# A change to a kernel

A Trainium2 kernel in raw Bass. Each change is traced through the code before it is run; then its result is given, and at the end why.

## The inputs

From the reference program:

~~~python
D_MODEL = 1024
BATCH = 1
SEQ = 256
DEPTH = 1
HEAD_DIM = 64
N_FOX_HEADS = 8
N_DSA_HEADS = 8
N_IDX_HEADS = 4
IDX_DIM = 64
TOPK_MAX = 256
Q_BLOCK = 128
N_BUCKETS = 32
MAX_DISTANCE = 128
D_FF = 4 * D_MODEL
EPS = 1e-6
FOX_W = N_FOX_HEADS * HEAD_DIM
DSA_W = N_DSA_HEADS * HEAD_DIM
SPLIT_SIZES = [
    FOX_W, FOX_W, FOX_W,
    N_FOX_HEADS,
    DSA_W, DSA_W, DSA_W,
    N_IDX_HEADS * IDX_DIM,
    IDX_DIM,
    N_IDX_HEADS,
    D_MODEL, D_MODEL,
]
D_IN = int(sum(SPLIT_SIZES))
SPLIT_POINTS = [int(v) for v in np.cumsum(SPLIT_SIZES)[:-1]]
DEPTH_2 = 2
CHUNK = 64
MEM_LEN = 256
N_A_LAYERS = DEPTH_2 // 2
N_B_LAYERS = DEPTH_2 - N_A_LAYERS
MEM_HEADS = 4
MEM_HEAD_DIM = 64
MEM_W = MEM_HEADS * MEM_HEAD_DIM
MAIN_W = D_MODEL - MEM_W
CONV_W = MAIN_W
CONV_K = 3
DIFF_HEAD_DIM = 64
DIFF_HEADS = MAIN_W // (2 * DIFF_HEAD_DIM)
DIFF_QK = DIFF_HEADS * DIFF_HEAD_DIM
ROPE_DIM = DIFF_HEAD_DIM // 4
ROPE_THETA = 500000.0
D_FF_2 = 4 * D_MODEL
SUBLN_EPS = 1e-5
def setup_inputs(seed=0):
    out = dict(first_inputs(seed))
    for name, value in second_inputs(seed + 1).items():
        if name != "x":
            out[name + "_2"] = value
    return out
def setup_inputs(seed=0):
    import zlib
    import numpy as np
    out = dict(_drawn_inputs(seed))
    spreads = {}
    factors = {'g_norm1': 3.106,
     'b_forget': 4.674,
     'g_norm2': 2.995,
     'norm_mlp_2': 4.221,
     'b_q_norm_2': 8.0,
     'b_lam_2': 3.909,
     'b_subln_2': 8.0,
     'kv_norm_2': 6.675,
     'k_norm_2': 8.0,
     'mem_norm_2': 8.0,
     'mem_q_norm_2': 8.0,
     'mem_k_norm_2': 8.0}
    for name, (base, spread) in spreads.items():
        noise = np.random.default_rng([zlib.crc32(name.encode()), seed]).standard_normal(out[name].shape)
        drawn = base * np.exp(spread * noise) if base else spread * noise
        out[name] = __import__('jax').numpy.asarray(drawn.astype(out[name].dtype))
    for name, factor in factors.items():
        out[name] = (out[name] * factor).astype(out[name].dtype)
    return out
~~~

## The kernel

This version passes the check below. Parts that the changes do not touch are left out, as marked.

~~~python
from contextlib import ExitStack
import numpy as np
import concourse.bass as bass
from concourse import mybir
F32 = mybir.dt.float32
F32R = mybir.dt.float32r
ALU = mybir.AluOpType
ACT = mybir.ActivationFunctionType
AX = mybir.AxisListType
P = 128
T = 256
TT = T // P
D = 1024
KT = D // P
# ... lines 15 to 33 left out
V_C, V_ADA, V_G1, V_G2, V_GF, V_MIX, V_MLP, V_KV, V_MEM = 0, 8, 56, 64, 72, 80, 96, 112, 120
V_CONV, V_SUBLN, V_BQ, V_K, V_MQ, V_MK = 128, 146, 147, 148, 149, 151
V_COLUMNS = 153
RING = 4
# ... lines 38 to 42 left out
ADA_FIRST = 8
def plan_loads():
    order = [("w", 0), ("a", 0), ("w", 1), ("a", 1), ("a", 2), ("w", 2)] + [("a", a) for a in range(3, ADA_FIRST)]
    order += [("w", 3), ("w", 4)]
    a = ADA_FIRST
    for n in range(5, N_UNITS):
        order.append(("w", n))
        if a < ADA_UNITS and n % 5 != 4:
            order.append(("a", a))
            a += 1
    return order
def plan_units(w):
    units = []
    def n_unit(name, src, col, user, pieces=None):
        cols = src.rearrange("(k p) n -> p k n", p=P)
        pieces = pieces or [(0, col, 256)]
        units.append(("N", name, [(at, cols[:, :, c:c + width]) for at, c, width in pieces], user))
    def k_unit(name, src, row, col, user=None):
        rows = src[row:row + 512, col:col + 512].rearrange("(k p) n -> p k n", p=P)
        units.append(("K", name, [(0, rows)], user))
# ... lines 63 to 70 stand in the diff
    for l in range(2):
        n_unit(f"mem{l}.k", w["w_mem_kv"][l], 0, "a")
        n_unit(f"mem{l}.v", w["w_mem_kv"][l], MEM_W, "a")
    w_in = w["w_in"]
    n_unit("idx.k", w_in, 0, "a", [(0, C_KI, 64), (64, C_KI, 128), (192, C_F, 64)])
    n_unit("idx.q", w_in, C_QI, "a")
    for c in (C_QF, C_KF, C_VF):
        n_unit("fox", w_in, c, "a")
        n_unit("fox", w_in, c + 256, "a")
    for i in range(4):
        n_unit("gate.fox", w_in, C_GF + 256 * i, "a")
# ... lines 82 to 94 left out
    for c, user in ((MAIN_W, "a"), (2 * MAIN_W, "v"), (0, "v")):
# ... lines 96 to 123 left out
J_MEM, J_H1, J_FOX, J_DSA, J_MERGED, J_H2, J_MLP0 = 0, 4, 8, 10, 12, 16, 20
J_H4, J_YM0, J_CONV, J_H5, J_MLP1 = 36, 40, 41, 44, 48
J_KV, J_MIX1, J_YM1, J_DIFF, J_H7, J_MLP2 = 64, 68, 72, 73, 76, 80
G_FOX, G_DSA, G_M0, G_M1 = 0, 4, 8, 10
class Count:
    def __init__(self):
        self.n, self.turn, self.per = 0, None, 0
    def up(self, k=1):
# ... lines 132 to 137 left out
        self.turn, self.per, self.entered = turn, per, self.n
# ... lines 139 to 141 left out
        self.turn = None
def host_tables():
    t = np.arange(P)
    ident = np.eye(P, dtype=np.float32)
# ... lines 146 to 149 left out
    consts = np.concatenate([ident, ones, heads2, causal], 1)
    chunks = np.concatenate([chunk, np.zeros((P, P), np.float32), chunk], 1)
    half = 8
# ... lines 153 to 171 left out
    return {"consts": consts, "chunks": chunks, "rope": rope, "buckets": buckets}
def two_blocks(nc, x, mem, w, vectors, tables, out):
    units = plan_units(w)
    assert len(units) == N_UNITS
    loads = plan_loads()
    slot_of, value_of, slot_count = {}, {}, [0] * RING
    for i, (kind, n) in enumerate(loads):
# ... lines 179 to 192 stand in the diff
    power_no = {name: i for i, name in enumerate(POWERS)}
    spread_no = {name: i for i, name in enumerate(SPREAD)}
    root_at, root_columns = {}, 0
    for name in POWERS:
        root_at[name] = root_columns
        root_columns += 2 if name.startswith("sum") else 8
    qk_no = {name: i for i, name in enumerate(QK_NORMS)}
    rope_no = {name: i for i, name in enumerate(ROPES)}
    ctx = ExitStack()
    with ctx:
        def sb(name, shape, dt=F32):
            return ctx.enter_context(nc.sbuf_tensor(name, shape, dt))
        def sem(name):
            return ctx.enter_context(nc.semaphore(name))
        w_raw = sb("w_raw", [P, RING, 2048])
# ... lines 208 to 215 stand in the diff
        qk = sb("qk", [P, 8, T])
        v_tok = sb("v_tok", [P, TT, 512])
        big = sb("big", [P, 16, T])
        head_bias = sb("head_bias", [P, HEADS, 384])
        idx = sb("idx", [P, 384])
        probs = sb("probs", [P, 2, 512])
        probsT = sb("probsT", [P, 2, 512])
        y_tok = sb("y_tok", [P, TT, 512])
        mem_k = sb("mem_k", [P, 2, 2, T])
        mem_v = sb("mem_v", [P, 2, TT, MEM_W])
        consts = sb("consts", [P, 4 * P])
        vec = sb("vec", [P, V_COLUMNS])
        ada = sb("ada", [P, 48])
        gs = sb("gs", [P, 2, KT])
# ... lines 230 to 237 left out
        ident, ones, heads2, causal = (consts[:, i * P:i * P + P] for i in range(4))
# ... lines 239 to 252 left out
        head_ones = heads2.rearrange("p (h d) -> p h d", d=HD)[:, :, 0]
        S_WI, S_MAX, S_NMAX, S_SUM, S_INV, S_DOT, S_LAM, S_NLAM = 8, 16, 20, 24, 32, 36, 38, 40
        S_DMAX, S_DNMAX, S_DSUM, S_DINV, S_OSS, S_ORSTD = 44, 52, 60, 68, 76, 80
        bank = [ctx.enter_context(nc.psum_tensor(f"bank{i}", [P, 512], F32)) for i in range(8)]
        lin, acc, ps_ada, ps_misc = bank[0:2], bank[2:6], bank[6], bank[7]
        SKEW = 384 + 1
        bias_dram = nc.dram_tensor("bias_rows", (HEADS, P * SKEW), F32, kind="Internal").ap()
        raw_full = [sem(f"raw_full{s}") for s in range(RING)]
# ... lines 261 to 267 stand in the diff
        vec_ready, sq_summed = sem("vec_ready"), sem("sq_summed")
        ada_used, ada_copied, ada_vector, ada_scaled, ada_part_sum = (sem(s) for s in (
            "ada_used", "ada_copied", "ada_vector", "ada_scaled", "ada_part_sum"))
        ada_done, ada_ready = sem("ada_done"), sem("ada_ready")
        xt_ready, sq_ready, sq_used, root_ready, spread_full, spread_read = (sem(s) for s in (
            "xt_ready", "sq_ready", "sq_used", "root_ready", "spread_full", "spread_read"))
        qk_normed, rope_cos, rope_done = (sem(s) for s in ("qk_normed", "rope_cos", "rope_done"))
        f_in, f_exp, f_ln, f_ready, sel_ready, f_bc, f_copied, fox_bias = (sem(s) for s in (
            "f_in", "f_exp", "f_ln", "f_ready", "sel_ready", "f_bc", "f_copied", "fox_bias"))
        idx_mm, idx_relu, idx_added, picked, dsa_bias = (sem(s) for s in (
            "idx_mm", "idx_relu", "idx_added", "picked", "dsa_bias"))
        score_mm, score_max, exp_done, turned, turned_copied, y_turned, y_copied = (sem(s) for s in (
            "score_mm", "score_max", "exp_done", "turned", "turned_copied", "y_turned", "y_copied"))
        branch_done, half_done = sem("branch_done"), sem("half_done")
        lam_dots, lam_exp = sem("lam_dots"), sem("lam_exp")
        d_score, d_max, d_exp, mixed, d_turned, d_copied, o_copied, o_sq, o_var, o_rstd, o_scaled = (sem(s) for s in (
            "d_score", "d_max", "d_exp", "mixed", "d_turned", "d_copied", "o_copied", "o_sq", "o_var", "o_rstd", "o_scaled"))
        CAUSAL_BLOCKS, CAUSAL_SPAN = [(0, 0, 0), (1, 0, 128), (1, 1, 256)], [(0, 128), (128, 384)]
# ... lines 286 to 289 left out
        def _(sp):
# ... lines 291 to 296 left out
            def slot_free(kind, n):
# ... lines 298 to 301 left out
                if kind == "w":
                    sp.wait_ge(lo_w, m + 1)
# ... lines 304 to 311 left out
            def load_ada(a):
                slot_free("a", a)
                s = slot_of["a", a]
                cols = w["w_ada"].rearrange("(k p) n -> p k n", p=P)[:, :, 256 * a:256 * a + 256]
                sp.dma_start(w_raw[:, s, :].rearrange("p (k n) -> p k n", k=KT), cols).then_inc(raw_full[s], 16)
# ... lines 317 to 319 left out
            def load_mlp(n0, up, down):
# ... lines 321 to 324 left out
                with sp.Fori(0, MLP_LOOPS) as turn:
                    for k in range(BODY):
                        n = n0 + 6 + k
                        is_up = k % 4 < 2
# ... lines 329 to 331 left out
                        sp.wait_ge(lo_w, free)
                        if is_up:
                            sp.dma_start(slot_view(n, 0, 256), up_cols[:, :, bass.ds(at, 256)])\
                                .then_inc(raw_full[n % RING], 16)
                        else:
                            c0 = 512 * (k % 2)
                            sp.dma_start(w_raw[:, n % RING, :].rearrange("p (j k n) -> p j k n", j=1, k=4),
                                         down_rows[:, bass.ds(at, 1), :, c0:c0 + 512]).then_inc(raw_full[n % RING], 16)
                for n in range(n0 + 30, n0 + 32):
                    load_unit(n)
            sp.dma_start(consts[:, :], tables["consts"]).then_inc(consts_in, 16)
            for half in range(2):
                sp.dma_start(memT[:, 4 * half:4 * half + 4, :], mem[:, 4 * half:4 * half + 4, :]).then_inc(mem_in[half], 16)
            sp.dma_start(vec[:, :], tables["vec"]).then_inc(vec_in, 16)
# ... lines 346 to 376 left out
        @block.tensor
        def _(pe):
            pairs = Count()
            def mm(dst, lhsT, rhs, start, stop):
                return pe.matmul(dst, lhsT, rhs, start=start, stop=stop, skip_group_check=True)
            def into_misc(name):
                if misc_no[name]:
# ... lines 384 to 391 stand in the diff
                banks = banks or [lin[lin_bank[n]]]
                kts, nts = (KT, 2) if units[n][0] == "N" else (4, 4)
                wh = w_hi[:, n % RING, :].rearrange("p (k n) -> p k n", k=kts)
                wl = w_lo[:, n % RING, :].rearrange("p (k n) -> p k n", k=kts)
                order = [(kt, nt) for kt in range(kts) for nt in range(nts)]
                if bank_order:
                    order = [(kt, 2 * b + i) for b in range(nts // 2) for kt in range(kts) for i in range(2)]
                steps = [(kt, nt, i) for kt, nt in order for i in range(3)]
                if job is not None:
                    steps = [(kt, nt, i) for kt, nt in order for i in (0, 2)] + [(kt, nt, 1) for kt, nt in order]
                parts, started = ((wh, hi), (wh, lo), (wl, hi)), set()
                for at, (kt, nt, i) in enumerate(steps):
                    if job is not None and kt % 2 == 0 and nt == 0 and i != 2:
                        pe.wait_ge(fresh_lo if i == 1 else fresh_hi, job + kt // 2 + 1)
                    a, b = parts[i]
                    bank_no = nt // 2
                    last = mm(banks[bank_no][:, (nt % 2) * T:(nt % 2) * T + T], a[:, kt, nt * P:nt * P + P],
                              b[:, first_tile + kt, :], start and bank_no not in started,
                              all(n != nt for _, n, _ in steps[at + 1:]))
                    started.add(bank_no)
                    if bank_order and kt == kts - 1 and nt == 1 and i == 2:
                        last.then_inc(half_done, 1)
                last.then_inc(unit_done, 1)
            def part(n, pair, hi, lo, first=False, last=False, products="hl"):
                wh, wl = (t[:, n % RING, :].rearrange("p (k n) -> p k n", k=KT) for t in (w_hi, w_lo))
# ... lines 417 to 423 left out
                if last:
                    ins.then_inc(unit_done, 1)
            def product_two(n, hi, lo, pairs, early=0):
                start_unit(n, None)
                for at, (pair, job) in enumerate(pairs[:early]):
                    pe.wait_ge(fresh_hi, job + 1)
                    part(n, pair, hi, lo, first=at == 0, products="h")
                for at, (pair, job) in enumerate(pairs[:early]):
                    if at == 0:
                        start_unit(n + 1, None)
                    part(n + 1, pair, hi, lo, first=at == 0, products="h")
                for at, (pair, job) in enumerate(pairs):
                    if at < early:
                        continue
                    pe.wait_ge(fresh_hi, job + 1)
                    for m in range(2):
                        if at == 0 and m == 1:
                            start_unit(n + 1, None)
                        part(n + m, pair, hi, lo, first=at == 0, products="h")
                for m in range(2):
                    for at, (pair, job) in enumerate(pairs):
                        pe.wait_ge(fresh_lo, job + 1)
# ... lines 446 to 451 stand in the diff
                wl = w_lo[:, n % RING, :].rearrange("p (k n) -> p k n", k=KT)
                for kt in range(KT):
                    for tt in range(TT):
                        for i, (a, b) in enumerate(((hi, wh), (lo, wh), (hi, wl))):
                            last = mm(lin[lin_bank[n]][:, tt * T:tt * T + T], a[:, kt, tt * P:tt * P + P], b[:, kt, :],
                                      kt == 0 and tt == 0 and i == 0, kt == KT - 1 and i == 2)
                last.then_inc(unit_done, 1)
            def ada_row_unit(j):
                slot = slot_of["a", 2 * j]
                tiles = w_raw[:, slot, :].rearrange("p (k n) -> p k n", k=KT)
# ... lines 462 to 486 left out
            def spread_sum(s, bank):
                name = f"sum{s}"
                pe.wait_ge(root_ready, power_no[name] + 1)
                if bank is ps_ada:
                    pe.wait_ge(spread_read, spread_no[name])
                for tt in range(TT):
                    at = root_at[name] + tt
                    last = mm(bank[:, tt * P:tt * P + P], root[:, at:at + 1].to_broadcast([P, P]), ident, True, True)
                last.then_inc(spread_full, 1)
            def qk_squares(name, n):
                into_misc("qk." + name)
                pe.wait_ge(evac_a, evac_value[n])
# ... lines 499 to 515 left out
            def rotate(name, src):
                into_misc("rope." + name)
                pe.wait_ge(qk_normed, qk_no["qk." + name] + 1)
                mm(ps_misc[:, :], perm, src, True, True).then_inc(misc_full, 1)
# ... lines 520 to 535 left out
            def attention(name, n_pairs, q_tile, k_tile, values, blocks, span, filler):
                scores(q_tile(0), k_tile(0), span)
                for g in range(n_pairs):
# ... lines 539 to 551 left out
                    for odd in range(2):
                        pe.wait_ge(turned_copied, 2 * G + odd + 1)
                        for tt in range(TT):
                            mine = [(s, c0) for t, s, c0 in blocks if t == tt]
                            for i, (s, c0) in enumerate(mine):
                                at = (2 * odd + tt) * HD
                                last = mm(ps_misc[:, at:at + HD], probsT[:, odd, c0:c0 + P], values(2 * g + odd, s),
                                          i == 0, i == len(mine) - 1)
                    last.then_inc(misc_full, 1)
            def finish_stream(n, hi, lo, s):
                product(n + 2, hi, lo)
                add_squares(s, 0)
                add_squares(s, 1)
                product(n + 3, hi, lo)
# ... lines 566 to 571 stand in the diff
            pe.wait_ge(vec_ready, 1)
            product(0, u_hi, u_lo, job=J_MEM)
            ada_row_unit(0)
            for q in range(4):
                add_squares(1, q)
            product_tok(1, u_hi, u_lo)
            qk_squares("mem0", 0)
            spread_sum(1, acc[3])
# ... lines 580 to 582 left out
            mm(ps_misc[0:HEADS, 0:384], rel[0:33, :], buckets[0:33, :], True, True).then_inc(misc_full, 1)
# ... lines 584 to 593 left out
            for n in range(N_IDX, N_GF):
# ... lines 595 to 603 left out
                if n == 5:
                    into_misc("wi")
                    pe.wait_ge(evac_a, evac_value[4])
# ... lines 607 to 609 left out
                if n == 6:
                    pe.wait_ge(evac_a, evac_value[5])
# ... lines 612 to 631 left out
            pe.wait_ge(evac_a, evac_value[11])
# ... lines 633 to 640 left out
            pe.wait_ge(fresh_ready, J_DSA)
            pe.wait_ge(evac_a, evac_value[N_GD - 1])
            attention("dsa", 4, lambda g: qk[:, g, :], lambda g: qk[:, 4 + g, :],
                      lambda h, s: v_tok[:, s, h * HD:h * HD + HD], CAUSAL_BLOCKS, CAUSAL_SPAN,
                      lambda g: with_ada(N_GD + g, product))
            product(N_BR, u_hi, u_lo, 0, acc[0:2], job=J_FOX)
            product(N_BR + 1, u_hi, u_lo, 0, acc[2:4])
            pe.wait_ge(misc_read, misc_no["dsa3"] + 1)
            to_T(acc[0:2], y_tok, y_turned, lambda q: pe.wait_ge(branch_done, q + 1))
            pe.wait_ge(fresh_ready, J_MERGED)
            product(N_BR + 2, u_hi, u_lo, 4, acc[0:2], job=J_DSA)
            pe.wait_ge(branch_done, 4)
            product(N_BR + 3, u_hi, u_lo, 4, acc[2:4], bank_order=True)
            product_two(N_OUT, h_hi, h_lo, in_order(J_MERGED), early=2)
# ... lines 655 to 670 stand in the diff
                    for k in range(2):
                        up(n0 + 6 + 4 * k, turn)
                        down(n0 + 8 + 4 * k, 1 + k, turn)
                down(n0 + 30, FF_STEPS - 1, last=True)
            pe.wait_ge(fresh_ready, J_H2)
            mlp(N_MLP0, 2, J_H2, J_MLP0)
            into_misc("sum3")
            pe.wait_ge(sq_summed, 1)
            for j in range(2):
                for tt in range(TT):
                    last = mm(ps_misc[:, 2 * j + tt:2 * j + tt + 1], sq_sum[:, j, tt * P:tt * P + P], ones[:, 0:1], True, True)
# ... lines 682 to 761 left out
            pe.wait_ge(fresh_ready, J_YM1 + 1)
            pe.wait_ge(evac_a, evac_value[N_V + 2])
            d_scores(0)
            for h in range(DIFF_HEADS):
# ... lines 766 to 777 left out
                for tt in range(TT):
                    mine = [(s, c0) for t, s, c0 in CAUSAL_BLOCKS if t == tt]
# ... lines 780 to 785 left out
                if h in (1, 2):
                    start_unit(N_O1 + h - 1, None)
                    pe.wait_ge(fresh_lo, J_YM1 + 1)
                    part(N_O1 + h - 1, 3, u_hi, u_lo, first=True)
                if h in (4, 5):
                    pe.wait_ge(fresh_lo, J_DIFF + 1)
                    part(N_O1 + h - 4, 0, u_hi, u_lo)
            pe.wait_ge(fresh_lo, J_DIFF + 2)
# ... lines 794 to 796 left out
            pe.wait_ge(fresh_hi, J_DIFF + 3)
            for m in range(2):
                part(N_O1 + m, 2, u_hi, u_lo, products="h")
            pe.wait_ge(fresh_lo, J_DIFF + 3)
# ... lines 801 to 805 left out
        def _(act):
# ... lines 807 to 816 left out
            def split_w(n, turn=None, late=False):
# ... lines 818 to 822 left out
                if n >= RING:
                    act.wait_ge(unit_done, at(n - RING + 1, BODY))
                act.activation(w_hi[:, n % RING, :], w_raw[:, slot, :], ACT.Copy).then_inc(hi_w, 1)
                if n in ada_after and not late:
                    scale_ada(ada_after[n])
            def split_h(job, hi, tile, turn=None, free=None):
                at = lambda value, per: value if turn is None else turn * per + value
                act.wait_ge(fresh_ready, at(job + 1, 4))
                if free:
                    act.wait_ge(unit_done, at(free, BODY))
                act.activation(flat(hi, tile, tile + 2), fresh[:, job % 2, :], ACT.Copy).then_inc(fresh_hi, 1)
            def evac(n, dst, func=ACT.Copy, scale=1.0):
                act.wait_ge(unit_done, n + 1)
                act.activation(dst, lin[lin_bank[n]][:, :], func, scale=scale).then_inc(evac_a, 1)
            def evac_qk(name, n, dst):
                act.wait_ge(unit_done, n + 1)
# ... lines 839 to 842 left out
                act.activation(probs[:, i % 2, :], lin[lin_bank[n]][:, :], ACT.Square).then_inc(evac_a, 1)
# ... lines 844 to 865 left out
            def copy_turned(name, g, G, width):
                before_me = misc_no[f"{name}{g}"]
                for odd in range(2):
# ... lines 869 to 872 left out
                    act.activation(probsT[:, odd, 0:width], acc[2 + odd][:, 0:width], ACT.Copy).then_inc(turned_copied, 1)
# ... lines 874 to 878 left out
            def copy_ada(i):
                act.wait_ge(ada_used, 2 * i + 2)
                act.activation(ada_row[:, 512 * i:512 * i + 512], ps_ada[0:1, :], ACT.Copy).then_inc(ada_copied, 1)
# ... lines 882 to 903 left out
            act.wait_ge(unit_done, 5)
            act.activation(ki, lin[lin_bank[4]][:, 0:T], ACT.Copy)
            act.activation(f_raw, lin[lin_bank[4]][:, T:2 * T], ACT.Copy).then_inc(evac_a, 1)
# ... lines 907 to 914 left out
            for h in range(IDX_HEADS):
# ... lines 916 to 918 left out
                act.activation(probs[:, h % 2, 0:384], acc[h][:, 0:384], ACT.Relu).then_inc(idx_relu, 1)
# ... lines 920 to 923 left out
            for q in range(4):
                act.wait_ge(f_bc, 4)
                act.activation(head_bias[:, 2 * q:2 * q + 2, 128:384], acc[q][:, :].rearrange("p (h s) -> p h s", h=2),
                               ACT.Copy, scale=-1.0).then_inc(f_copied, 1)
            split_w(12)
            evac(9, flat(qk, 6, 8))
            for n in (10, 11):
                split_w(n + AHEAD)
                act.wait_ge(unit_done, n + 1)
                c0 = 256 * (n - 10)
                act.activation(v_tok[:, :, c0:c0 + 256], lin[lin_bank[n]][:, :].rearrange("p (t c) -> p t c", t=TT),
                               ACT.Copy).then_inc(evac_a, 1)
# ... lines 936 to 951 left out
            for i in range(4, 6):
                n = N_DSA + i
                split_w(n + AHEAD)
                act.wait_ge(unit_done, n + 1)
                c0 = 256 * (i - 4)
                act.activation(v_tok[:, :, c0:c0 + 256], lin[lin_bank[n]][:, :].rearrange("p (t c) -> p t c", t=TT),
                               ACT.Copy).then_inc(evac_a, 1)
# ... lines 959 to 976 left out
            for q in range(4):
                split_h(J_H2 + q, h_hi, 2 * q)
            def mlp(n0, job_u, ahead=AHEAD):
                def up_step(n, step, turn=None, first=0):
                    at = lambda value, per: value if turn is None else turn * per + value
                    job = job_u + 2 * step
                    free = n0 + 6 + 4 * (step - 2) if step >= 2 else None
                    for half in range(2):
                        split_w(n + half + ahead, turn)
                        if half:
# ... lines 987 to 993 stand in the diff
                        if half == 0 and pending is not None:
                            free = n0 + 6 + 4 * (pending - 2) if pending >= 2 else None
                            split_h(job_u + 2 * pending + 1, u_hi, 4 * (pending % 2) + 2, turn, free)
                up_step(n0, 0)
                split_h(job_u + 1, u_hi, 2)
                up_step(n0 + 2, 1)
                down_step(n0 + 4, 0, pending=1)
                with act.Fori(0, MLP_LOOPS) as turn:
                    for k in range(2):
                        up_step(n0 + 6 + 4 * k, 2 + k, turn)
                        down_step(n0 + 8 + 4 * k, 1 + k, turn, pending=2 + k)
# ... lines 1005 to 1057 left out
            def evac_v_unit(i):
                act.wait_ge(unit_done, N_V + i + 1)
                act.activation(diff_v[:, :, 256 * i:256 * i + 256],
                               lin[lin_bank[N_V + i]][:, :].rearrange("p (t c) -> p t c", t=TT), ACT.Copy).then_inc(evac_a, 1)
# ... lines 1062 to 1081 left out
            for h in range(DIFF_HEADS):
# ... lines 1083 to 1085 left out
                act.activation(probsT[:, h % 2, 0:384], ps_ada[:, 0:384], ACT.Copy).then_inc(d_copied, 1)
# ... lines 1087 to 1106 left out
        def _(pool):
            def split_h(job, lo, hi, tile, turn=None):
                pool.wait_ge(fresh_hi, job + 1 if turn is None else turn * 4 + (job + 1))
                pool.tensor_tensor(flat(lo, tile, tile + 2), fresh[:, job % 2, :], flat(hi, tile, tile + 2).bitcast(F32),
                                   ALU.subtract).then_inc(fresh_lo, 1)
# ... lines 1112 to 1125 left out
            def link(ins):
                ins.then_inc(chain_g, 1)
                pool.wait_ge(chain_g, chain.up())
            def ada_unit(a):
# ... lines 1130 to 1135 left out
                pool.tensor_tensor(ada_late[:, a % 2, :], tiles[:, 0, :], tiles[:, 1, :], ALU.add).then_inc(ada_part_sum, 1)
# ... lines 1137 to 1155 left out
            pool.tensor_tensor(head_bias[:, :, 2 * P:3 * P], head_bias[:, :, 2 * P:3 * P], mask, ALU.add).then_inc(fox_bias, 1)
# ... lines 1157 to 1165 left out
            pool.tensor_tensor(head_bias[:, :, P:3 * P], toeplitz, idx[:, P:3 * P].unsqueeze(1).to_broadcast([P, HEADS, 2 * P]),
                               ALU.add).then_inc(dsa_bias, 1)
# ... lines 1168 to 1230 left out
        def _(dve):
            chain, halves = Count(), Count()
            def link(ins):
                ins.then_inc(chain_v, 1)
                dve.wait_ge(chain_v, chain.up())
            def split_w(n, turn=None):
                if n >= N_UNITS:
                    return
                dve.wait_ge(hi_w, n + 1 if turn is None else turn * BODY + (n + 1))
                dve.tensor_tensor(w_lo[:, n % RING, :], w_raw[:, slot_of["w", n], :], w_hi[:, n % RING, :].bitcast(F32),
                                  ALU.subtract).then_inc(lo_w, 1)
            def ada_unit(a):
                slot = slot_of["a", a]
                tiles, part = w_raw[:, slot, :].rearrange("p (k n) -> p k n", k=KT), big[:, 8 + a // 2, :]
# ... lines 1245 to 1254 left out
            def mean_square(name, eps=EPS):
                from_misc(name)
                width, count = (2, D) if name.startswith("sum") else (8, HD)
                dve.tensor_scalar(root[:, root_at[name]:root_at[name] + width], ps_misc[:, 0:width], 1.0 / count, eps,
                                  ALU.mult, ALU.add).then_inc(misc_read, 1)
            def fresh_slot(job):
                if job >= 2:
                    dve.wait_ge(fresh_lo, job - 1)
                return fresh[:, job % 2, :]
            def normed(job, gains, rstd, shift=None, src=xT):
                for q in range(4):
                    dst = fresh_slot(job + q)
                    for i in range(2):
                        k = 2 * q + i
                        last = dve.scalar_tensor_tensor(out=dst[:, i * T:i * T + T], in0=src[:, k, :], scalar=gains[:, k:k + 1],
                                                        in1=rstd[:, 0:T], op0=ALU.mult, op1=ALU.mult)
                    if shift is not None:
                        link(last)
                        for i in range(2):
                            k = 2 * q + i
                            last = dve.tensor_scalar(dst[:, i * T:i * T + T], dst[:, i * T:i * T + T], shift[:, k:k + 1], None,
                                                     ALU.add)
                    last.then_inc(fresh_ready, 1)
# ... lines 1278 to 1284 left out
            def rope_add(name, dst):
# ... lines 1286 to 1292 left out
                dve.tensor_tensor(dst, rope_sin, rope_cosines[:, i % 2, :], ALU.add).then_inc(rope_done, 1)
# ... lines 1294 to 1322 left out
            def y_copy(job, bank_no, y_no):
                dve.wait_ge(y_turned, y_no)
                dve.tensor_copy(fresh_slot(job), acc[bank_no][:, :]).then_inc(fresh_ready, 1)
# ... lines 1326 to 1328 left out
            dve.tensor_scalar(vec[:, V_MQ:V_MQ + 2], vec[:, V_MQ:V_MQ + 2], HD ** -0.5, None, ALU.mult).then_inc(vec_ready, 1)
# ... lines 1330 to 1341 left out
            dve.tensor_copy(bias_row[0:HEADS, :], ps_misc[0:HEADS, 0:384]).then_inc(misc_read, 1)
# ... lines 1343 to 1346 left out
            dve.tensor_tensor(ada[:, 0:16], ps_ada[:, 0:16], vec[:, V_ADA:V_ADA + 16], ALU.add).then_inc(ada_ready, 1)
# ... lines 1348 to 1361 left out
            dve.wait_ge(evac_a, evac_value[4])
# ... lines 1363 to 1374 left out
            dve.tensor_tensor_scan(f_cum[64:64 + HEADS, :], ones[64:64 + HEADS, 0:1].to_broadcast([HEADS, T]), z, 0.0,
                                   ALU.mult, ALU.add).then_inc(f_ready, 1)
# ... lines 1377 to 1413 left out
            def sigmoid(n, tile):
                dve.wait_ge(evac_a, evac_value[n])
# ... lines 1416 to 1437 left out
            for half in range(2):
                split_w(N_BR + half + AHEAD)
                dve.wait_ge(unit_done, N_BR + half + 1)
                for q in (2 * half, 2 * half + 1):
                    gate = flat(big, 2 * q, 2 * q + 2)
                    dve.tensor_tensor(gate, gate, acc[q][:, :], ALU.mult).then_inc(branch_done, 1)
            for q in range(2):
                y_copy(J_DSA + q, q, 2 + q + 1)
            for half in range(2):
                split_w(N_BR + 2 + half + AHEAD)
                if half == 0:
                    dve.wait_ge(unit_done, N_BR + 2 + 1)
                for q in (2 * half, 2 * half + 1):
                    if q == 2:
                        dve.wait_ge(half_done, halves.up())
                    if q == 3:
                        dve.wait_ge(unit_done, N_BR + 3 + 1)
                    gate = flat(big, 8 + 2 * q, 8 + 2 * q + 2)
                    link(dve.tensor_tensor(gate, gate, acc[q][:, :], ALU.mult))
                    dve.tensor_tensor(fresh_slot(J_MERGED + q), gate, flat(big, 2 * q, 2 * q + 2), ALU.add)\
                        .then_inc(fresh_ready, 1)
# ... lines 1459 to 1462 left out
            for i in range(4):
# ... lines 1464 to 1466 left out
                dve.wait_ge(unit_done, n + 1)
                for j in range(2):
                    k = 2 * i + j
                    last = dve.scalar_tensor_tensor(out=xT[:, k, :], in0=lin[lin_bank[n]][:, j * T:j * T + T],
                                                    scalar=ada[:, 16 + k:17 + k], in1=xT[:, k, :], op0=ALU.mult, op1=ALU.add)
                    if j == 0:
                        continue
                    last.then_inc(evac_v, 1)
                dve.drain().then_inc(xt_ready, 1)
            split_w(N_OUT + 3 + AHEAD)
            mean_square("sum2")
            dve.wait_ge(spread_full, spread_no["sum2"] + 1)
            normed(J_H2, gs[:, 1, :], ps_ada, ada[:, 24:32])
            rstd_read()
            def mlp(n0, job_u, gate=None, ahead=AHEAD):
                def up_step(n, step, turn=None):
# ... lines 1483 to 1491 stand in the diff
                up_step(n0, 0)
                up_step(n0 + 2, 1)
                down_step(n0 + 4)
                with dve.Fori(0, MLP_LOOPS) as turn:
                    for k in range(2):
                        up_step(n0 + 6 + 4 * k, 2 + k, turn)
                        down_step(n0 + 8 + 4 * k, turn)
                down_step(n0 + 30)
                for q in range(4):
                    if q % 2 == 0:
                        dve.wait_ge(half_done, halves.up())
                    else:
                        dve.wait_ge(unit_done, n0 + 30 + q // 2 + 1)
                    if gate is None:
                        pair = flat(xT, 2 * q, 2 * q + 2)
                        dve.tensor_tensor(pair, acc[q][:, :], pair, ALU.add).then_inc(xt_ready, 1)
# ... lines 1508 to 1514 left out
            for q in range(4):
# ... lines 1516 to 1518 left out
                for half in range(2):
                    cols = slice(half * T, half * T + T)
# ... lines 1521 to 1534 left out
            dve.tensor_scalar(root[:, at + 2:at + 4], ps_misc[:, 2:4], 1.0 / D, None, ALU.mult).then_inc(misc_read, 1)
            dve.wait_ge(spread_full, spread_no["sum4"] + 1)
            for q in range(4):
# ... lines 1538 to 1542 left out
                dst = fresh_slot(J_H4 + q)
# ... lines 1544 to 1549 left out
                last.then_inc(fresh_ready, 1)
            dve.wait_ge(fresh_ready, J_H4 + 4)
# ... lines 1552 to 1558 left out
            def conv(i):
                n = N_CONV + 3 + i
                dve.wait_ge(unit_done, n + 1)
                dve.wait_ge(evac_a, evac_value[N_CONV + i])
                c = flat(big, 2 * i, 2 * i + 2)
                dve.tensor_tensor(c, c, lin[lin_bank[n]][:, :], ALU.mult).then_inc(evac_v, 1)
                dve.wait_ge(evac_v, evac_value[n])
# ... lines 1566 to 1583 left out
            for i in range(3):
                n = N_CONV + 6 + i
                split_w(n + AHEAD)
                dve.wait_ge(unit_done, n + 1)
                dst = fresh_slot(J_CONV + i)
                dve.tensor_tensor(dst, flat(big, 6 + 2 * i, 8 + 2 * i), lin[lin_bank[n]][:, :], ALU.mult).then_inc(evac_v, 1)
                dve.drain().then_inc(fresh_ready, 1)
            def residual(n0, splits):
                for i in range(4):
                    n = n0 + i
                    if i in splits and i < 3:
                        split_w(n + AHEAD)
                    dve.wait_ge(unit_done, n + 1)
                    pair = flat(xT, 2 * i, 2 * i + 2)
                    dve.tensor_tensor(pair, lin[lin_bank[n]][:, :], pair, ALU.add).then_inc(evac_v, 1)
                    dve.drain().then_inc(xt_ready, 1)
                if 3 in splits:
                    split_w(n0 + 3 + AHEAD)
# ... lines 1602 to 1608 stand in the diff
            dve.wait_ge(spread_full, spread_no["sum6"] + 1)
            normed(J_KV, vec[:, V_KV:V_KV + 8], ps_ada)
            normed(J_MIX1, vec[:, V_MIX + 8:V_MIX + 16], ps_ada)
            rstd_read()
            dve.wait_ge(late_in, 48)
            split_w(N_K + AHEAD)
            dve.tensor_tensor_reduce(lam_in[:, 0, :], lam_in[:, 0, :], lam_in[:, 1, :], 1.0, 0.0, ALU.mult, ALU.add,
                                     stat[:, S_DOT:S_DOT + 1])
            dve.tensor_tensor_reduce(lam_in[:, 2, :], lam_in[:, 2, :], lam_in[:, 3, :], 1.0, 0.0, ALU.mult, ALU.add,
# ... lines 1618 to 1692 left out
            def o_mean(h):
                dve.wait_ge(o_sq, h + 1)
                at = 2 * (h % 2)
                dve.tensor_scalar(stat[:, S_ORSTD + at:S_ORSTD + at + 2], stat[:, S_OSS + at:S_OSS + at + 2], 1.0 / (2 * HD),
                                  SUBLN_EPS, ALU.mult, ALU.add).then_inc(o_var, 1)
# ... lines 1698 to 1704 left out
            def o_take(h):
                job = J_DIFF + h // 2
                from_misc(f"oT{h}")
                dst = fresh_slot(job)[:, (h % 2) * T:(h % 2) * T + T]
                dve.tensor_scalar(dst, ps_misc[:, 0:T], vec[:, V_SUBLN:V_SUBLN + 1], None, ALU.mult).then_inc(misc_read, 1)
                if h % 2:
                    dve.drain().then_inc(fresh_ready, 1)
# ... lines 1712 to 1722 left out
                if h >= 1:
                    o_scale(h - 1)
                o_copy(h)
            o_mean(DIFF_HEADS - 1)
            o_take(DIFF_HEADS - 2)
            o_scale(DIFF_HEADS - 1)
            o_take(DIFF_HEADS - 1)
# ... lines 1730 to 1736 stand in the diff
            "w_out": "w_out", "w_mlp1": "w_mlp1", "w_mlp2": "w_mlp2", "a_w_in": "a_w_in_2", "b_w_q": "b_w_q_2",
            "w_kv": "w_kv_2", "w_mem_kv": "w_mem_kv_2", "w_o": "w_o_2", "w_up": "w_up_2", "w_down": "w_down_2"}
_VECTORS = {"rel_bias": "rel_bias", "b_forget": "b_forget", "b_lam": "b_lam_2"}
_COLUMNS = ("c", "b_ada", "g_norm1", "g_norm2", "g_final", "norm_mix_2", "norm_mlp_2", "kv_norm_2", "mem_norm_2",
            "a_conv_2", "b_subln_2")
_HEAD_COLUMNS = ("b_q_norm_2", "k_norm_2", "mem_q_norm_2", "mem_k_norm_2")
def kernel(**inputs):
    import numpy as _np
# ... lines 1745 to 1767 left out
~~~

## The check

Each version is built for the chip and then run in the instruction-level simulator with its race detector on. The run must end, and the outputs must be finite and agree with the reference within bounds. A version can fail by a data race, a semaphore race, a deadlock, NaN or inf, wrong values, a read of memory that it has not written, or a refusal by the build. The simulator fills memory that was never written with NaN and refuses most reads of bytes that still belong to an earlier tile.

## Change 1, to the kernel above

~~~diff
--- before.py
+++ after.py
@@ -63,8 +63,8 @@
     def mlp(name, up, down):
         for j in range(FF_STEPS + 1):
             if j < FF_STEPS:
-                n_unit(f"{name}.up", up, 512 * j, "a")
-                n_unit(f"{name}.up", up, 512 * j + 256, "a")
+                n_unit(f"{name}.up", up, 512 * j, "v")
+                n_unit(f"{name}.up", up, 512 * j + 256, "v")
             if j >= 1:
                 k_unit(f"{name}.down", down, 512 * (j - 1), 0)
                 k_unit(f"{name}.down", down, 512 * (j - 1), 512)
@@ -179,14 +179,25 @@
         slot_count[i % RING] += 16 * (len(units[n][2]) if kind == "w" else 1)
         slot_of[kind, n], value_of[kind, n] = i % RING, slot_count[i % RING]
     assert all(slot_of["w", n] == n % RING for n in range(N_MLP0, N_UNITS))
-    lin_bank, before, evac_value = [], [], []
-    emptied, order = {"a": 0, "v": 0}, []
-    for n, (_, _, _, user) in enumerate(units):
-        lin_bank.append(len(order) % 2 if user else None)
-        before.append(order[-2] if user and len(order) >= 2 else None)
+    lin_bank, up_banks, ups_before, before, evac_value = [], {}, {}, [], []
+    emptied, order, ups, last_of = {"a": 0, "v": 0}, 0, 0, {}
+    for n, (_, name, _, user) in enumerate(units):
+        is_up = name.endswith(".up")
+        if is_up:
+            up_banks[n], ups_before[n], ups = (0, 1) if ups % 2 == 0 else (6, 7), ups, ups + 1
+        lin_bank.append(order % 2 if user and not is_up else None)
+        mine = up_banks[n] if is_up else (lin_bank[n],) if user else ()
+        owed = {}
+        for b in mine:
+            if b in last_of:
+                who, value = last_of[b]
+                owed[who] = max(owed.get(who, 0), value)
+        before.append(sorted(owed.items()))
         if user:
             emptied[user] += 1
-            order.append((user, emptied[user]))
+            order += not is_up
+            for b in mine:
+                last_of[b] = (user, emptied[user])
         evac_value.append(emptied[user] if user else None)
     misc_no = {name: i for i, name in enumerate(MISC)}
     misc_no["sum4"] = misc_no["sum3"]
@@ -208,8 +219,8 @@
         w_hi = sb("w_hi", [P, RING, 2048], F32R)
         w_lo = sb("w_lo", [P, RING, 2048], F32R)
         xT = sb("xT", [P, KT, T])
-        h_hi = sb("h_hi", [P, KT, T], F32R)
-        h_lo = sb("h_lo", [P, KT, T], F32R)
+        h_parts = sb("h_parts", [P, 2, KT, T], F32R)
+        h_hi, h_lo = h_parts[:, 0], h_parts[:, 1]
         u_hi = sb("u_hi", [P, KT, T], F32R)
         u_lo = sb("u_lo", [P, KT, T], F32R)
         fresh = sb("fresh", [P, 2, 512])
@@ -261,7 +272,8 @@
         consts_in, vec_in, x_in, small_in = (sem(s) for s in ("consts_in", "vec_in", "x_in", "small_in"))
         mem_in = [sem(f"mem_in{i}") for i in range(2)]
         bias_out, bias_in, late_in, y_out = (sem(s) for s in ("bias_out", "bias_in", "late_in", "y_out"))
-        hi_w, lo_w, unit_done, evac_a, evac_v = (sem(s) for s in ("hi_w", "lo_w", "unit_done", "evac_a", "evac_v"))
+        hi_w, lo_w, unit_done, evac_a, evac_v, up_half = (sem(s) for s in (
+            "hi_w", "lo_w", "unit_done", "evac_a", "evac_v", "up_half"))
         fresh_ready, fresh_hi, fresh_lo = sem("fresh_ready"), sem("fresh_hi"), sem("fresh_lo")
         chain_v, chain_a, chain_g = sem("chain_v"), sem("chain_a"), sem("chain_g")
         misc_full, misc_read = sem("misc_full"), sem("misc_read")
@@ -384,8 +396,7 @@
                     pe.wait_ge(misc_read, misc_no[name])
             def start_unit(n, turn):
                 pe.wait_ge(lo_w, n + 1 if turn is None else turn * BODY + (n + 1))
-                if before[n]:
-                    user, value = before[n]
+                for user, value in before[n]:
                     pe.wait_ge(evac_a if user == "a" else evac_v, value if turn is None else turn * 4 + value)
             def product(n, hi, lo, first_tile=0, banks=None, start=True, turn=None, bank_order=False, job=None):
                 start_unit(n, turn)
@@ -446,6 +457,36 @@
                         part(n + m, pair, hi, lo, last=at == 3, products="l")
             def in_order(job):
                 return [(pair, job + pair) for pair in range(4)]
+            def up_product(n, turn=None):
+                start_unit(n, turn)
+                wh, wl = (t[:, n % RING, :].rearrange("p (k n) -> p k n", k=KT) for t in (w_hi, w_lo))
+                for kt in range(KT):
+                    for nt in range(2):
+                        dst, cols = bank[up_banks[n][nt]], slice(nt * P, nt * P + P)
+                        mm(dst[:, :].rearrange("p (s t) -> p s t", s=2), wh[:, kt, cols], h_parts[:, :, kt, :], kt == 0, False)
+                        last = mm(dst[:, 0:T], wl[:, kt, cols], h_hi[:, kt, :], False, kt == KT - 1)
+                last.then_inc(unit_done, 1)
+            def up_first_two(n, job):
+                for m in range(2):
+                    start_unit(n + m, None)
+                for kt in range(KT):
+                    if kt % 2 == 0:
+                        pe.wait_ge(fresh_hi, job + kt // 2 + 1)
+                    for m in range(2):
+                        wh, wl = (t[:, (n + m) % RING, :].rearrange("p (k n) -> p k n", k=KT) for t in (w_hi, w_lo))
+                        for nt in range(2):
+                            dst, cols = bank[up_banks[n + m][nt]], slice(nt * P, nt * P + P)
+                            mm(dst[:, 0:T], wh[:, kt, cols], h_hi[:, kt, :], kt == 0, False)
+                            mm(dst[:, 0:T], wl[:, kt, cols], h_hi[:, kt, :], False, kt == KT - 1)
+                for m in range(2):
+                    wh = w_hi[:, (n + m) % RING, :].rearrange("p (k n) -> p k n", k=KT)
+                    for kt in range(KT):
+                        if kt % 2 == 0:
+                            pe.wait_ge(fresh_lo, job + kt // 2 + 1)
+                        for nt in range(2):
+                            dst, cols = bank[up_banks[n + m][nt]], slice(nt * P, nt * P + P)
+                            last = mm(dst[:, T:2 * T], wh[:, kt, cols], h_lo[:, kt, :], False, kt == KT - 1)
+                    last.then_inc(unit_done, 1)
             def product_tok(n, hi, lo):
                 start_unit(n, None)
                 wh = w_hi[:, n % RING, :].rearrange("p (k n) -> p k n", k=KT)
@@ -566,6 +607,8 @@
                 add_squares(s, 2)
                 add_squares(s, 3)
             pe.wait_ge(consts_in, 16)
+            for b in (ps_ada, ps_misc):
+                mm(b[:, :], ident, consts[:, :], True, True)
             for q in range(4):
                 add_squares(0, q)
             spread_sum(0, acc[0])
@@ -655,16 +698,16 @@
             finish_stream(N_OUT, h_hi, h_lo, 2)
             def mlp(n0, s, job_h, job_u):
                 def up(n, turn=None):
-                    product(n, h_hi, h_lo, turn=turn)
-                    product(n + 1, h_hi, h_lo, turn=turn)
+                    up_product(n, turn)
+                    up_product(n + 1, turn)
                 def down(n, step, turn=None, last=False):
                     ready = job_u + 2 * step + 2
                     pe.wait_ge(fresh_lo, ready if turn is None else turn * 4 + ready)
                     for half in range(2):
                         product(n + half, u_hi, u_lo, 4 * (step % 2), acc[2 * half:2 * half + 2], start=step == 0,
                                 turn=turn, bank_order=last)
-                spread_sum(s, ps_ada)
-                product_two(n0, h_hi, h_lo, in_order(job_h))
+                spread_sum(s, acc[0])
+                up_first_two(n0, job_h)
                 up(n0 + 2)
                 down(n0 + 4, 0)
                 with pe.Fori(0, MLP_LOOPS) as turn:
@@ -987,7 +1030,9 @@
                             split_h(job, u_hi, 4 * (step % 2), turn, free)
                         act.wait_ge(unit_done, at(n + half + 1, BODY))
                         act.wait_ge(fresh_lo, at(job + half - 1, 4))
-                        act.activation(fresh[:, half, :], lin[half][:, :], ACT.Relu).then_inc(evac_a, 1)
+                        for i, b in enumerate(up_banks[n + half]):
+                            last = act.activation(fresh[:, half, i * T:i * T + T], bank[b][:, T:2 * T], ACT.Copy)
+                        last.then_inc(up_half, 1)
                 def down_step(n, step, turn=None, pending=None):
                     for half in range(2):
                         split_w(n + half + ahead, turn)
@@ -1483,9 +1528,14 @@
                     at = lambda value, per: value if turn is None else turn * per + value
                     for half in range(2):
                         split_w(n + half + ahead, turn)
-                        dve.wait_ge(evac_a, at(evac_value[n + half], 4))
-                        dve.tensor_tensor(fresh[:, half, :], fresh[:, half, :], fresh[:, half, :], ALU.mult)\
-                            .then_inc(fresh_ready, 1)
+                        dve.wait_ge(up_half, at(ups_before[n + half] + 1, 4))
+                        for i, b in enumerate(up_banks[n + half]):
+                            part = fresh[:, half, i * T:i * T + T]
+                            last = dve.tensor_tensor(part, bank[b][:, 0:T], part, ALU.add)
+                        last.then_inc(evac_v, 1)
+                        dve.wait_ge(evac_v, at(evac_value[n + half], 4))
+                        dst = fresh[:, half, :]
+                        dve.scalar_tensor_tensor(out=dst, in0=dst, scalar=0.0, in1=dst, op0=ALU.max, op1=ALU.mult)                            .then_inc(fresh_ready, 1)
                 def down_step(n, turn=None):
                     for half in range(2):
                         split_w(n + half + ahead, turn)
@@ -1602,7 +1652,7 @@
             residual(N_O0, (0, 1, 2, 3))
             mean_square("sum5")
             dve.wait_ge(spread_full, spread_no["sum5"] + 1)
-            normed(J_H5, vec[:, V_MLP:V_MLP + 8], ps_ada)
+            normed(J_H5, vec[:, V_MLP:V_MLP + 8], acc[0])
             rstd_read()
             mlp(N_MLP1, J_MLP1)
             mean_square("sum6")
@@ -1730,7 +1780,7 @@
             residual(N_O1, (1, 2))
             mean_square("sum7")
             dve.wait_ge(spread_full, spread_no["sum7"] + 1)
-            normed(J_H7, vec[:, V_MLP + 8:V_MLP + 16], ps_ada)
+            normed(J_H7, vec[:, V_MLP + 8:V_MLP + 16], acc[0])
             rstd_read()
             mlp(N_MLP2, J_MLP2, ahead=AHEAD - 1)
 _WEIGHTS = {"w_ada": "w_ada", "w_in": "w_in", "w_branch_fox": "w_branch_fox", "w_branch_dsa": "w_branch_dsa",
~~~

### Trace

1. The hunks in order:
- `plan_units`: the MLP up units change user from "a" to "v".
- Unit planning: up units get bank pairs (0,1) or (6,7). `before[n]` becomes a list of the waits owed for the unit's banks, one per evacuating engine, and `ups_before` counts up units.
- `h_parts` replaces the two tensors h_hi and h_lo, same bytes.
- New semaphore `up_half`.
- `start_unit` loops over `before[n]`.
- New `up_product` and `up_first_two`, writing banks 0, 1, 6, 7.
- PE start: an identity product into ps_ada and ps_misc, full width.
- PE `mlp`: `spread_sum(s, acc[0])`, with the new up functions.
- ACT `up_step`: copies columns T:2T of both banks into fresh, increments `up_half`.
- DVE `up_step`: adds columns 0:T, increments `evac_v`, then max and multiply.
- `normed(J_H5, ...)` and `normed(J_H7, ...)` read acc[0] where they read ps_ada.

2. Bank planning. Each MLP has eight steps of two up units: N_MLP0 takes (0,1) and N_MLP0+1 takes (6,7). The 16 up units per MLP keep the parity for the next MLP. In the first MLP's Fori, unit n0+6 has `ups_before` 4 and bank pair (0,1), and n0+7 has 5 and (6,7). A turn covers two steps, so four up units: `up_half` advances 4 per turn, matching `at(ups_before[n + half] + 1, 4)`. `evac_v` also advances 4, matching `turn * 4 + value`. The down units have no user. The counts close.

3. Operands. In `up_product` the moving operand `h_parts[:, :, kt, :]` is 2 x 256 = 512 columns and the output is one full bank of 512 fp32, which the Trainium skill's PSUM page allows. The first matmul has start set at kt == 0 and covers the whole bank. The wl product then adds on columns 0:T only. Columns T:2T hold wh*lo. The sum of the two halves is the same three products as before. Each nt has its own bank, so no start clears another group's bits.

4. `up_first_two`: does the late h_lo product into T:2T accumulate on stale data? At kt == 0 the start matmul on columns 0:T clears the whole 2 KiB bank's bits, and nothing sets T:2T before the first h_lo matmul. That one therefore overwrites, and kt 1 to 7 accumulate. It closes by the zero-region rule on that same page.

5. Evacuation. ACT waits `unit_done`, then `fresh_lo` at job + half - 1, which frees the slot. It copies both halves and increments `up_half` on the second. DVE waits `up_half` before it reads the banks and fresh, so ACT and DVE do not meet in a bank. The DVE additions increment `evac_v` and the next instruction waits for it, so the in-place max and multiply is ordered. max(x, 0) * x equals relu(x) squared. `scalar_tensor_tensor` has both inputs in fresh, same partitions. This closes.

6. Banks 6 and 7 also serve ps_ada and ps_misc. `last_of` knows only units, so every other user of those banks needs its own ordering. For bank 7: before MLP0, `mean_square("sum2")` reads ps_misc, and PE's `spread_sum` waits for `root_ready`, which follows from that mean square (the GpSimd root step is left out). After MLP0, `into_misc("sum3")` is followed by a wait on `sq_summed`. The last down product also waited for `fresh_lo` of the last step, behind the DVE reads of bank 7. No fault is shown here.

7. Bank 6, readers of the spread rstd. PE now writes the spread of sums 2, 5 and 7 to acc[0], since `mlp` runs `spread_sum(s, acc[0])` for every call. `mlp(N_MLP0, 2, J_H2, J_MLP0)` makes s = 2 one of them. The DVE readers are:
- `normed(J_H5, ..., acc[0])`, changed.
- `normed(J_H7, ..., acc[0])`, changed.
- `normed(J_H2, gs[:, 1, :], ps_ada, ada[:, 24:32])`, printed in the kernel and touched by no hunk.

So the first MLP norm waits `spread_full` for sum2, which now stands for acc[0], and multiplies by `rstd[:, 0:T]` of ps_ada. That bank holds whatever an earlier user left. It is not unwritten, because the start-up identity product covered the whole bank.

8. What does PE do to bank 6 meanwhile? After the spread, `up_first_two(N_MLP0, J_H2)` runs `start_unit` for both units. N_MLP0+1 is the first up unit ever on banks 6 and 7, so its `before` is empty. The other wait is `lo_w` >= N_MLP0+2. Could that hold PE back until the norm is over? `split_w(12)` stands before `evac(9, ...)` and units 10 and 11 use `split_w(n + AHEAD)`, so AHEAD is 3. DVE runs `split_w(N_OUT + 3 + AHEAD)`, which is unit N_MLP0+2 as the four N_OUT units precede N_MLP0, before `mean_square("sum2")`. The `lo_w` wait is thus already met and holds nothing.

9. Trace of the norm. DVE q = 0 reads ps_ada twice, adds the shift and raises `fresh_ready` to J_H2+1. ACT splits it and raises `fresh_hi` to J_H2+1. PE passes `pe.wait_ge(fresh_hi, job + kt // 2 + 1)` at kt = 0. For m = 0 it writes banks 0 and 1. For m = 1, nt = 0 it writes `bank[6][:, 0:T]` with start set. DVE's q = 1 waits only in `fresh_slot`, for `fresh_lo` >= J_H2, and then reads `ps_ada[:, 0:T]`. No semaphore leads from DVE's q = 1, 2 or 3 reads to PE's first write of bank 6, since `fresh_hi` J_H2+1 covers q = 0 only. `rstd_read()` comes after all four and `up_first_two` does not wait on it. The bytes are the same, one side writes, and nothing orders them. The PSUM page also makes two engines in one bank and quadrant a collision.

10. The same question for H5 and H7: DVE reads acc[0], bank 2, while PE writes banks 0, 1, 6 and 7. The first acc write is `down(n0 + 4, 0)`, which waits `fresh_lo` of the MLP's own jobs, and those come from DVE after the norm. These close.

11. Ranking. The unordered pair in step 9 exists on every schedule and arises inside the first MLP's norm. The stale scale of step 7 would also give wrong values, but only when the output is compared at the end. The race detector should therefore speak first, over ps_ada between PE's up product and the DVE norm of J_H2. No wait in the change points at a deadlock.

Verdict before the run: it fails with a data race (chance of passing: 3 in 100).

### Result

The version failed with a data race.

~~~text
PsumBankConflict: PSUM bank conflict (core 0): PE WRITE(bank6) and the earlier DVE READ(bank6) both use PSUM bank 6, partitions 0-31, and nothing orders them: the earlier instruction is DVE instruction #316 and engine PE is only synchronized with DVE instructions through #314.
Prior Instruction I-9127 : DVE TensorScalarPtr out=[dt.float32@fresh_set+768:[[1024, 128], [1, 256]]] in=[dt.float32@xT_set+768:[[2048, 128], [1, 256]], dt.float32@gs_set+11:[[16, 128], [1, 1]], dt.float32@bank6_set:[[512, 128], [1, 256]]] op0=AluOpType.mult reverse0=False op1=AluOpType.mult reverse1=False apply_transpose=False is_tensor_scalar_addr=False is_scalar_tensor_tensor=True is_tensor_tensor_scan=False negate_second_output=False  update:S[chain_v]++1
Current Instruction I-2731 :  PE Matmult out=[dt.float32@bank6_set:[[512, 128], [1, 256]]] in=[dt.float32r@h_parts_set:[[4096, 128], [1, 256]], dt.float32r@w_hi_set+6144:[[8192, 128], [1, 128]]] start_tensor_calc=True stop_tensor_calc=False tile_size=(128, 128) tile_position=(0, 0) 
~~~

## Trying a fix

Step 9 found this race. `gs_set+11` and `xT_set+768` are k = 3, the second read of q = 1; `w_hi_set+6144` is ring slot 3 in the start matmul on bank 6. Step 7's untouched J_H2 line is the fault: its norm must read `acc[0]`, where `spread_sum` writes.

~~~diff
--- before.py
+++ after.py
@@ -1522,5 +1522,5 @@
             mean_square("sum2")
             dve.wait_ge(spread_full, spread_no["sum2"] + 1)
-            normed(J_H2, gs[:, 1, :], ps_ada, ada[:, 24:32])
+            normed(J_H2, gs[:, 1, :], acc[0], ada[:, 24:32])
             rstd_read()
             def mlp(n0, job_u, gate=None, ahead=AHEAD):
~~~

All three MLP norms then read bank 2, which holds the spread sum. PE next writes it in `down(n0 + 4, 0)`, behind `fresh_lo` of jobs that DVE produces after the norm. Earlier DVE reads of `acc[0]` precede `mean_square("sum2")`, hence `root_ready`. No semaphore count changes. The remaining risk is a second fault in the later users of banks 6 and 7, or in left-out lines; it looks small. Chance of passing: 88 in 100.

The patched version passed the check.

The pass confirms that reading `acc[0]` closes the race, in the simulator only, as the patched version was not run on a chip. The outputs also agree with the reference, so the scale is the right one. The patch cures the fault by making the reader follow its writer. It adds no wait and gives up nothing of change 1. The J_H5 and J_H7 norms already read `acc[0]`, so no printed place is left to mend.

## Why change 1 failed

The deciding rule is the message's ordering check: a write to a bank must be ordered behind an earlier read of it by another engine. The Trainium skill's PSUM page gives the chip's side: engines that meet in one bank and quadrant raise an error, and colliding reads mostly return wrong data. Before the change the up units used only `lin`, banks 0 and 1. Even without an overlap in time, the norm would use a bank that does not hold this rstd, so a chip would be harmed (not run).

The trace in hindsight. Step 9 decided it, with step 7 supplying the missed reader: the unordered write and read that step 9 names are the ones reported. Step 8's empty `before` holds, since N_MLP0+1 is the first unit on banks 6 and 7. Its AHEAD of 3 is inferred from `split_w(12)` beside `evac(9, ...)`, since the definition is left out. Step 6 rests partly on left-out lines for bank 7. The pass of the patched version settles that doubt, and step 10's, for the simulator only. Step 7's second fault, the stale scale, never got its own message, because the race stopped the run first; the same line cures both.

To carry over. When a change moves a broadcast result to another PSUM bank and gives the old bank to a new writer, list every reader of the old name, including those no hunk touches. Point each one that needs the moved result at the new bank, and check that every access left on the old bank is ordered with the new writer's.
